# A change to a kernel

A Trainium2 kernel in raw Bass for eight cores. Each change is traced through the code before it is run; then its result is given, and at the end why.

## The inputs

From the reference program:

~~~python
D_MODEL = 1024
BATCH = 8
SEQ = 2048
DEPTH = 1
N_MEM = 256
CONV_DIM = 512
CONV_WIDTH = 31
N_HEADS = 8
N_KV_HEADS = 2
HEAD_DIM = 64
WINDOW = 128
BLOCK = 128
N_MEM_HEADS = 4
MEM_HEAD_DIM = 128
N_BUCKETS = 32
MAX_DISTANCE = 128
N_BRANCHES = 3
D_FF = int(math.ceil(8 * D_MODEL / 3 / 256)) * 256
DEEPNORM_ALPHA = (2 * DEPTH) ** 0.25
DEEPNORM_BETA = (8 * DEPTH) ** -0.25
LN_EPS = 1e-5
NEG_INF = -1e30
ATTN_Q_DIM = N_HEADS * HEAD_DIM
KV_DIM = N_KV_HEADS * HEAD_DIM
MEM_DIM = N_MEM_HEADS * MEM_HEAD_DIM
IN_WIDTHS = (2 * CONV_DIM, ATTN_Q_DIM, KV_DIM, KV_DIM, MEM_DIM, N_BRANCHES * D_MODEL)
IN_DIM = sum(IN_WIDTHS)
kernel_name = "hybrid_conv_window_gqa_memory_encoder"
def setup_inputs(seed: int = 0) -> dict:
    key = jax.random.key(seed)
    ks = jax.random.split(key, 24)
    f32 = jnp.float32
    L = DEPTH
    def nrm(k, shape, scale):
        return jax.random.normal(k, shape, f32) * scale
    beta = DEEPNORM_BETA
    return {
        "x": nrm(ks[0], (BATCH, SEQ, D_MODEL), 1.0),
        "mem": nrm(ks[1], (BATCH, N_MEM, D_MODEL), 1.0),
        "rel_bias": nrm(ks[2], (N_BUCKETS, N_HEADS), 0.5),
        "w_in": nrm(ks[3], (L, D_MODEL, IN_DIM), D_MODEL ** -0.5),
        "b_gate": nrm(ks[4], (L, N_BRANCHES * D_MODEL), 0.1),
        "conv_dw_w": nrm(ks[5], (L, CONV_WIDTH, CONV_DIM), CONV_WIDTH ** -0.5),
        "conv_dw_b": nrm(ks[6], (L, CONV_DIM), 0.02),
        "conv_ln_g": 1.0 + nrm(ks[7], (L, CONV_DIM), 0.02),
        "conv_ln_b": nrm(ks[8], (L, CONV_DIM), 0.02),
        "w_conv_out": nrm(ks[9], (L, CONV_DIM, D_MODEL), beta * CONV_DIM ** -0.5),
        "attn_sink": nrm(ks[10], (L, N_HEADS), 0.5),
        "w_attn_out": nrm(ks[11], (L, ATTN_Q_DIM, D_MODEL), beta * ATTN_Q_DIM ** -0.5),
        "w_mem_kv": nrm(ks[12], (L, D_MODEL, 2 * MEM_DIM), D_MODEL ** -0.5),
        "w_mem_out": nrm(ks[13], (L, MEM_DIM, D_MODEL), beta * MEM_DIM ** -0.5),
        "w_o": nrm(ks[14], (L, D_MODEL, D_MODEL), beta * D_MODEL ** -0.5),
        "ln1_g": 1.0 + nrm(ks[15], (L, D_MODEL), 0.02),
        "ln1_b": nrm(ks[16], (L, D_MODEL), 0.02),
        "w_ffn_in": nrm(ks[17], (L, D_MODEL, 2 * D_FF), D_MODEL ** -0.5),
        "w_ffn_out": nrm(ks[18], (L, D_FF, D_MODEL), beta * D_FF ** -0.5),
        "ln2_g": 1.0 + nrm(ks[19], (L, D_MODEL), 0.02),
        "ln2_b": nrm(ks[20], (L, D_MODEL), 0.02),
    }
~~~

## The kernel

This version passes the check below. Parts that the changes do not touch are left out, as marked.

~~~python
import math
import numpy as np
import concourse.bass as bass
import concourse.mybir as mybir
from concourse.bass_utils import run_bass_kernel_spmd
F32 = mybir.dt.float32
BF16 = mybir.dt.bfloat16
ALU = mybir.AluOpType
AF = mybir.ActivationFunctionType
D = 1024
T = 2048
NMEM = 256
# ... lines 13 to 29 left out
class Eng:
# ... lines 31 to 39 left out
    def wait(self, deps):
        for tok in _flat(deps):
            if tok[0] == "E":
                _, src, v = tok
# ... lines 44 to 48 left out
                if self.plan is not None:
                    self.eng.wait_ge(src.sem, src.vmap[v])
            else:
                sem, val = tok
# ... lines 53 to 57 left out
    def run(self, fn, deps=(), inc=True):
        self.wait(deps)
        ins = fn()
        if inc:
            self.v += 1
            if self.plan is None or self.v in self.plan[self.name]:
                ins.then_inc(self.sem, 1)
                self.real += 1
                self.vmap[self.v] = self.real
            return ("E", self, self.v)
        return None
    def tok(self):
        return ("E", self, self.v)
class Slot:
# ... lines 72 to 74 left out
    def tok(self):
        return (self.sem, self.count)
# ... lines 77 to 85 left out
def _build(plan):
    nc = bass.Bass("TRN2", target_bir_lowering=False)
    def din(name, shape):
        return nc.dram_tensor(name, list(shape), F32, kind="ExternalInput").ap()
    x_d = din("x", [T, D])
    xt_d = din("xt", [128, 4, 8, 512])
    memt_d = din("memt", [128, 8, NMEM])
    rbp_d = din("rbp", [32, 8])
    sinkp_d = din("sinkp", [1, 8])
    onehot_d = din("onehot", [32, 512])
    relvalid_d = din("relvalid", [1, 512])
    bgate_d = din("bgate", [128, 24])
    dwsc_d = din("dwsc", [128, 128])
    cvec_d = din("cvec", [128, 12])
    w_glu_d = din("w_glu", [128, 4, 2, 8, 128])
    w_q_d = din("w_q", [128, 8, 512])
# ... lines 102 to 108 stand in the diff
    w_f2_d = din("w_f2", [128, 22, D])
    ln1_d = din("ln1", [2, D])
    ln2_d = din("ln2", [2, D])
    out_d = nc.dram_tensor("out", [T, D], F32, kind="ExternalOutput").ap()
    gexp_d = nc.dram_tensor("gexp_scratch", [8, 512], BF16, kind="Internal")
    u_d = nc.dram_tensor("u_scratch", [128, 4, T + 48], BF16, kind="Internal")
    w1b_d = nc.dram_tensor("w1_bf16_cache", [22, 128, 4, 4, 128], BF16, kind="Internal").ap()
    y_d = nc.dram_tensor("y_scratch", [T, D], F32, kind="Internal").ap()
    pe = Eng(nc, nc.tensor, "pe", plan)
    act = Eng(nc, nc.scalar, "act", plan)
    dve = Eng(nc, nc.vector, "dve", plan)
    pool = Eng(nc, nc.gpsimd, "pool", plan)
    sp = Eng(nc, nc.sync, "sp", plan)
    engines = [pe, act, dve, pool, sp]
# ... lines 123 to 126 left out
    def dma(e, out, in_, slot, deps=()):
        e.wait(deps)
        e.eng.dma_start(out=out, in_=in_).then_inc(slot.sem, 16)
        slot.count += 16
        return slot.tok()
    ARENA = nc.alloc_sbuf_tensor("arena", [128, int(203.75 * KB) // 2], BF16)
    def V(kb, shape, dt=BF16, p0=0):
        esz = 2 if dt == BF16 else 4
        n = 1
        for s in shape[1:]:
            n *= s
        off = int(round(kb * KB))
        a = ARENA[p0:p0 + shape[0], off // 2: off // 2 + (n * esz) // 2]
        if dt != BF16:
            a = a.bitcast(dt)
        if len(shape) >= 3:
            names = "abcdefg"[:len(shape) - 1]
            pat = "p (" + " ".join(names) + ") -> p " + " ".join(names)
            a = a.rearrange(pat, **{nm: shape[i + 1] for i, nm in enumerate(names[:-1])})
        return a
# ... lines 147 to 149 left out
    bgate = nc.alloc_sbuf_tensor("bgate_sb", [128, 24], F32)
# ... lines 151 to 155 left out
    stt = nc.alloc_sbuf_tensor("stt", [128, 4, 4], F32)
    mvt = nc.alloc_sbuf_tensor("mvt", [128, 4, 4], F32)
    hsum = nc.alloc_sbuf_tensor("hsum", [128, 2, 16], F32)
    eps_t = nc.alloc_sbuf_tensor("eps_t", [128, 3], F32)
    rs16 = nc.alloc_sbuf_tensor("rs16", [128, 32], F32)
# ... lines 161 to 163 left out
    ps = nc.alloc_psum_tensor("ps", [128, 8, 512], F32)
    psb = ps[:].bitcast(BF16)
    class Banks:
# ... lines 167 to 181 left out
        def alloc(self, n=1):
            if self.split:
                return self._take((self.pairs if n == 2 else self.singles).pop(0), n)
            if n == 2 and self.ptr % 2:
                self.ptr = (self.ptr + 1) % 8
            b = self.ptr
            self.ptr = (self.ptr + n) % 8
            return self._take(b, n)
        def release(self, b, tok, n=1):
            for i in range(n):
                self.free[b + i].append(tok)
                self.busy[b + i] = False
            if self.split:
                (self.pairs if n == 2 else self.singles).append(b)
# ... lines 196 to 198 left out
    banks = Banks()
    def bank2(b):
        return ps[:, b:b + 2, :].rearrange("p a b -> p (a b)")
    def mm(out, lhsT, rhs, start, stop, deps=(), inc=False, onto=False):
        return pe.run(lambda: nc.tensor.matmul(out, lhsT, rhs, start=start, stop=stop, skip_group_check=onto), deps, inc)
    xT = V(0, [128, 4, 8, 512])
# ... lines 205 to 208 left out
    UW = T + 48
    U0 = V(68, [128, 4, UW])
    qT = V(84.5, [128, 4, T])
    qmT = V(100.5, [128, 4, T])
# ... lines 213 to 247 left out
    def load(out, in_, deps=(), e=None, name="ld"):
        return dma(e or pool, out, in_, new_slot(name), deps)
    t_glu, t_xt = {}, [[None] * 2 for _ in range(4)]
# ... lines 251 to 285 left out
    t_bg = dve.run(lambda: nc.vector.tensor_scalar(
# ... lines 287 to 309 left out
    def group8(lhs, rhs, k, deps, out=None):
        b, dd = banks.alloc(1)
        for kc in range(8):
            tk = mm(ps[:, b, :], lhs(kc), rhs(kc), kc == 0, kc == 7,
                    [dd, deps, t_xt[k][0]] if kc == 0 else [t_xt[k][kc // 4]], inc=(kc == 7))
        return b, tk
    t_u, t_q, t_k, t_v, t_qm = {}, {}, {}, {}, {}
# ... lines 317 to 320 left out
        b, tk = group8(lambda kc: wglu[:, c, 1, kc, :], lambda kc: xT[:, k, kc, :], k, [t_glu[c, 1]])
# ... lines 322 to 329 left out
        b, tk = group8(lambda kc: wglu[:, c, 0, kc, :], lambda kc: xT[:, k, kc, :], k, [t_glu[c, 0]])
        r, t = gpend.pop((k, c))
        t_u[k, c] = dve.run(lambda: nc.vector.scalar_tensor_tensor(
            out=U0[:, c, 32 + k * 512:32 + (k + 1) * 512], in0=th2[r], scalar=1.0, in1=ps[:, b, :],
            op0=ALU.add, op1=ALU.mult), [tk, t])
# ... lines 335 to 339 left out
        b, tk = group8(lambda kc: wq[:, kc, h * 128:(h + 1) * 128], lambda kc: xT[:, k, kc, :], k, [t_wq])
# ... lines 341 to 343 left out
        b, tk = group8(lambda kc: wkv[:, kc, 0:128], lambda kc: xT[:, k, kc, :], k, [t_wkv])
        t_k[k] = evac(kT[:, k * 512:(k + 1) * 512], ps[:, b, :], [tk])
        banks.release(b, t_k[k])
    def p_v(k):
        b, dd = banks.alloc(1)
# ... lines 349 to 356 left out
        b, tk = group8(lambda kc: wqm[:, kc, h * 128:(h + 1) * 128], lambda kc: xT[:, k, kc, :], k, [t_wqm])
# ... lines 358 to 361 left out
    def p_mk(h):
        b, dd = banks.alloc(1)
        for kc in range(8):
# ... lines 365 to 368 left out
    def p_mv(mc):
        b, dd = banks.alloc(1)
        for kc in range(8):
# ... lines 372 to 389 left out
    def setup_bias():
        b, dd = banks.alloc(1)
# ... lines 392 to 403 left out
    def setup_rev():
        for kb in range(3):
            src = bass.AP(Brev.tensor, Brev[:, 0, kb * 128 + 127:kb * 128 + 128].offset,
# ... lines 407 to 429 left out
    def uq_issue(i):
        k, c = cunits[i]
        r3 = i % 3
        deps = [uq_free[r3], btab["st"], btab["cw"]] + [ud_tok[kk, c] for kk in range(max(k - 1, 0), min(k + 2, 4))]
        for r in range(4):
            lo = 32 + 512 * k - 15 + r
            src = bass.AP(u_d, c * UW + lo, [[4 * UW, 32], [32 * 4 * UW, 4], [1, 540]])
            uq_tok[i] = dma(sp, UQr[r3][32 * r:32 * r + 32, :, 0:540], src, uq_slot[r3], deps)
    cst = {"cv": [[], [], [], []], "h": [[], [], [], []], "q": [[], [], [], []], "tr": [], "row": [], "bfree": [], "sp": []}
    t_sT = {}
    def conv_steps(k):
        steps = []
        S = {}
        def conv_c(c):
            i = 4 * k + c
            assert len(t_mv) == 2
            b, dd = banks.alloc(1)
            for jg in range(8):
                for j in range(4):
                    tk = mm(ps[32 * j:32 * j + 32, b, :], cw[:, c, j * 8 + jg, :], UQr[i % 3][:, j, 4 * jg:4 * jg + 512],
                            jg == 0, jg == 7, [dd, btab["cw"], uq_tok[i]] if jg == 0 and j == 0 else (),
                            inc=(jg == 7 and j == 3))
# ... lines 452 to 461 left out
        def stats():
            b, dd = banks.alloc(1)
# ... lines 464 to 474 left out
            t1 = dve.run(lambda: nc.vector.tensor_scalar(
                out=mv[:, 0:4], in0=ps[:, b, 0:4], scalar1=1.0 / 512, scalar2=None, op0=ALU.mult), [t_b, cst["sp"]])
            t2 = dve.run(lambda: nc.vector.tensor_scalar(
                out=ex, in0=ps[:, b, 4:8], scalar1=1.0 / 512, scalar2=LN_EPS, op0=ALU.mult, op1=ALU.add), [t_b])
            banks.release(b, t2)
            t3 = dve.run(lambda: nc.vector.tensor_tensor(out=tmp, in0=mv[:, 0:4], in1=mv[:, 0:4], op=ALU.mult), [t1])
            S["v"] = dve.run(lambda: nc.vector.tensor_tensor(out=ex, in0=ex, in1=tmp, op=ALU.subtract), [t2, t3])
        def split():
# ... lines 483 to 486 left out
            for i in range(3):
                o = sp3[:].rearrange("p b (s i) -> p i s b", s=2)[:, i]
                src = v if i == 0 else r
# ... lines 490 to 494 left out
        def tr():
            b, dd = banks.alloc(1)
# ... lines 497 to 502 left out
        def bcast():
            b, dd = banks.alloc(2)
# ... lines 505 to 512 left out
        def fin(c):
            t_z1 = dve.run(lambda: nc.vector.tensor_tensor(out=cvs[c], in0=cvs[c], in1=rstdb, op=ALU.mult), [S["z0", c]])
            cst["bfree"] = [t_z1]
            def fin_th():
# ... lines 517 to 519 left out
                t_th = act.run(lambda: nc.scalar.activation(
# ... lines 521 to 549 left out
    t_oT = {}
    def w_S(n, kb):
# ... lines 552 to 554 left out
        b, dd = banks.alloc(2)
# ... lines 556 to 563 left out
        t_p = act.run(lambda: nc.scalar.activation(flat, bank2(b), AF.Exp, scale=0.125), [tk, PTw_free[rp], btab["t"]])
        banks.release(b, t_p, 2)
        def mult():
# ... lines 567 to 570 left out
    def w_V(n):
        res = wst["S", n]
        assert otm_free[n % 2] is not None
        b, dd = banks.alloc(2)
        for g in range(2):
            for h in range(4):
                for i, (kblk, rp, t_b) in enumerate(res):
                    tk = mm(ps[:, b + g, h * 128: h * 128 + 65], PTw[rp][:, g, h * 128:(h + 1) * 128],
                            vaug[:, kblk, g, :], i == 0, i == len(res) - 1,
                            [t_b, dd, t_v[kblk // 4], t_vones] if g + h == 0 else (),
                            inc=(g == 1 and h == 3 and i == len(res) - 1))
# ... lines 582 to 598 left out
    def w_T(n):
        b, dd = banks.alloc(1)
# ... lines 601 to 603 left out
        for c4 in range(4):
            t_tr = pe.run(lambda: nc.tensor.transpose(
# ... lines 606 to 608 left out
        src = psb[:, b, 0:512].rearrange("p (a b) -> p a b", a=4)
        t_oT[n] = dve.run(lambda: nc.vector.tensor_copy(qT[:, :, n * 128:(n + 1) * 128], src), [t_tr])
# ... lines 611 to 628 left out
    t_omT = {}
    scale_m = 1.0 / math.sqrt(128.0)
    def m_S(u):
        tt, h = munits[u]
        r = u % 2
        b, dd = banks.alloc(2)
# ... lines 635 to 640 left out
    def m_V(u):
        tt, h = munits[u]
# ... lines 643 to 645 left out
        b, dd = banks.alloc(2)
# ... lines 647 to 656 left out
        den = bass.AP(pst, base + 128, [[pstr, 128], [512, 2], [256, 2]])
        num = bass.AP(pst, base, [[pstr, 128], [512, 2], [256, 2], [1, 128]])
        t_rc = dve.run(lambda: nc.vector.reciprocal(dn[:, 0:4].rearrange("p (a b) -> p a b", a=2), den), [tk])
        rd_b = bass.AP(mdn, dn[:, 0:1].offset, [[mdn[:].ap[0][0], 128], [2, 2], [1, 2], [0, 128]])
        t_o = dve.run(lambda: nc.vector.tensor_tensor(
            out=omtm[r].rearrange("p (a b) c -> p a b c", a=2), in0=num, in1=rd_b, op=ALU.mult), [t_rc, om_free[r]])
        banks.release(b, t_o, 2)
        mst["V", u] = t_o
        om_free[r] = None
    def m_T(u):
        tt, h = munits[u]
        r = u % 2
        t_o = mst.pop(("V", u))
        b, dd = banks.alloc(1)
        for tbl in range(4):
            t_tr = pe.run(lambda: nc.tensor.transpose(
                psb[:, b, tbl * 128:(tbl + 1) * 128], omtm[r][:, tbl, :], ident_bf[:]),
                [t_o, dd, t_ident] if tbl == 0 else (), inc=(tbl == 3))
        om_free[r] = [t_tr]
        t_omT[u] = evac(qmT[:, h, tt * 512:(tt + 1) * 512], psb[:, b, 0:512], [t_tr])
        banks.release(b, t_omT[u])
    mdn = nc.alloc_sbuf_tensor("mdn", [128, 2, 4], F32)
    def m_steps(u):
        def s():
            if u < 16:
                m_S(u)
        def v():
            if 1 <= u <= 16:
# ... lines 685 to 696 stand in the diff
    def load_wg(dp, deps):
        r = dp % 2
        for b in range(3):
            t_wg[dp, b] = load(wgs[r][:, b], w_g_d[:, dp, b], deps)
            if b == 0:
                t_wo_[dp] = load(wos[r], w_out_d[:, dp])
    def cache_w1(n):
        j0 = w1c["j"]
        w1c["j"] = min(22, j0 + n)
# ... lines 706 to 720 stand in the diff
            gb[r], ps[:, bk, :], AF.Tanh, bias=bgate[:, b * 8 + dc:b * 8 + dc + 1], scale=0.5), [tk, gb_free[r], t_bg])
        banks.release(bk, t)
        c_state[b] = (r, t)
    def c_out(dp, tt, dci, b):
        wo = wos[dp % 2]
        if b == 0:
            src = lambda kc: U0[:, kc, 512 * tt:512 * tt + 512]
            dep = [t_sT[tt, c] for c in range(4)]
        elif b == 1:
            src = lambda kc: qT[:, kc, 512 * tt:512 * tt + 512]
            dep = [t_oT[n] for n in range(4 * tt, 4 * tt + 4)]
        else:
            src = lambda kc: qmT[:, kc, 512 * tt:512 * tt + 512]
            dep = [t_omT[u] for u in range(4 * tt, 4 * tt + 4)]
        bk, dd = banks.alloc(1)
        for kc in range(4):
            tk = mm(ps[:, bk, :], wo[:, b, kc, dci * 128:(dci + 1) * 128], src(kc), kc == 0, kc == 3,
                    [dd, t_wo_[dp], dep] if kc == 0 else (), inc=(kc == 3))
        r, t = c_state[b]
        t_y = dve.run(lambda: nc.vector.scalar_tensor_tensor(
            out=gb[r], in0=gb[r], scalar=1.0, in1=ps[:, bk, :], op0=ALU.add, op1=ALU.mult), [tk, t])
        banks.release(bk, t_y)
        c_state["y", b] = t_y
        c_state["last"] = tk
        if b == 1:
            r0 = c_state[0][0]
            c_state["s"] = pool.run(lambda: nc.gpsimd.tensor_tensor(out=gb[r0], in0=gb[r0], in1=gb[r], op=ALU.add),
                                    [c_state["y", 0], t_y])
            gb_free[r] = [c_state["s"]]
        elif b == 2:
            r0 = c_state[0][0]
            t_mg[dp, tt, dci] = pool.run(lambda: nc.gpsimd.tensor_tensor(
                out=merged[dp][:, dci, tt * 512:(tt + 1) * 512], in0=gb[r0], in1=gb[r], op=ALU.add), [c_state["s"], t_y])
            gb_free[r0] = [t_mg[dp, tt, dci]]
            gb_free[r] = [t_mg[dp, tt, dci]]
    def c_main(dp, tt):
        out = []
        for dci in range(2):
            for b in range(3):
# ... lines 760 to 765 stand in the diff
        for ch in order:
            queues[ch][at[ch]][1]()
            at[ch] += 1
            tick()
        assert all(at[k] == len(queues[k]) for k in queues)
    def straight(items):
        for _, f in items:
            f()
            tick()
    def g_list(k, cs=range(4)):
        return [it for c in cs for it in ((1.7, lambda c=c: g_gate(k, c)), (1.7, lambda c=c: g_a(k, c)))]
    def q_list(k):
# ... lines 778 to 782 left out
    def run(fn):
        return (0.0, fn)
    def cat(ls):
        return [x for l in ls for x in l]
    W = [w_steps(n) for n in range(17)]
    M = [m_steps(u) for u in range(17)]
    CV = [conv_steps(k) for k in range(4)]
    for k in (1, 2):
        CV[k].insert(-3, CV[k + 1].pop(0))
    straight(g_list(0, [0]))
    setup_bias()
    t_wq = load(wq, w_q_d)
    t_wkv = load(wkv, w_kv_d)
    t_wqm = load(wqm, w_qm_d)
    t_memt = load(memT, memt_d)
    t_wmk = [load(wmk[:, i], w_mkv_d[:, i]) for i in range(2)]
    load_xt(2)
    load_xt(3)
    straight(g_list(0, [1]) + [run(setup_cw)] + g_list(1, [0, 1]) +
          g_list(0, [2]) + g_list(1, [2]) + g_list(0, [3]) + g_list(1, [3]))
    for i in range(3):
        uq_load(i)
    straight(q_list(0) + [run(setup_rev)] + kv_list(0) + q_list(1) + kv_list(1))
    mkv = [(0.9, lambda h=h: p_mk(h)) for h in range(4)] + [(1.7, lambda mc=mc: p_mv(mc)) for mc in range(2)]
    wg_slot = [new_slot("wga") for _ in range(3)]
    wos_slot = new_slot("wosa")
# ... lines 809 to 815 stand in the diff
            assert (3, 3) in t_q
            t_wo_[0] = dma(pool, wos[0][:, b], w_out_d[:, 0, b], wos_slot, [pe.tok()])
        return (2.0, go, lambda: (3, 3) in t_q)
    def load_b():
        load_wg(1, [[t_sT[3, c] for c in range(4)]])
# ... lines 821 to 826 stand in the diff
    while due:
        tick()
# ... lines 829 to 836 stand in the diff
    x1b = [V(62 + 2 * i, [128, D]) for i in range(3)]
    w2 = [V(68 + 2 * j, [128, D]) for j in range(22)]
    actT = [V(116.5 + 2 * j, [128, 1024]) for j in range(20)] + [V(54, [128, 1024]), V(56, [128, 1024])]
    w1s = [V(o, [128, 7, 4, 128]) for o in (32, 39, 46, 186.5)]
    TU = [V(168.5 + 2 * i, [128, 512], F32) for i in range(3)]
# ... lines 842 to 859 stand in the diff
    e_state = {}
    a_tok = {}
# ... lines 862 to 868 stand in the diff
            w1_tok[u] = dma(sp, w1s[u % 4][:, 0:4], w1b_d[u % 22], w1_slot[u % 4], [w1_free[u % 4], w1_raw[u % 22]])
# ... lines 870 to 896 stand in the diff
        st = stt[:, k % 4, :]
        return act.run(lambda: nc.scalar.activation(junk, buf, AF.Square, accum_out=st[:, 1:2]), deps)
    def ln_tiny(t_st, k, sum_ap, ei):
        st = stt[:, k % 4, :]
        mv = mvt[:, k % 4, :]
        t1 = dve.run(lambda: nc.vector.tensor_scalar(
            out=mv[:, 0:1], in0=sum_ap, scalar1=1.0 / D, scalar2=None, op0=ALU.mult), [t_st])
        t2 = dve.run(lambda: nc.vector.scalar_tensor_tensor(
            out=mv[:, 1:2], in0=mv[:, 0:1], scalar=mv[:, 0:1], in1=eps_t[:, ei:ei + 1],
            op0=ALU.mult, op1=ALU.subtract), [t1, t_eps])
        return dve.run(lambda: nc.vector.scalar_tensor_tensor(
            out=mv[:, 1:2], in0=st[:, 1:2], scalar=1.0 / D, in1=mv[:, 1:2], op0=ALU.mult, op1=ALU.subtract), [t2])
    def ln_rstd(t3, k, out):
        return pool.run(lambda: nc.gpsimd.tensor_tensor(
            out=out, in0=mvt[:, k % 4, 1:2], in1=eps_t[:, 2:3], op=ALU.pow), [t3, t_eps])
    def ln_center(buf, tab, k, deps):
        return dve.run(lambda: nc.vector.scalar_tensor_tensor(
            out=buf, in0=buf, scalar=mvt[:, k % 4, 0:1], in1=tab, op0=ALU.subtract, op1=ALU.mult), deps)
    def ln_scale(buf, dst, rs, tab, deps):
        return dve.run(lambda: nc.vector.scalar_tensor_tensor(
            out=dst, in0=buf, scalar=rs, in1=tab, op0=ALU.mult, op1=ALU.add), deps)
    def ln_scale_ap(buf, rs, tab, deps):
        t = act.run(lambda: nc.scalar.activation(buf, buf, AF.Identity, scale=rs), deps)
        return pool.run(lambda: nc.gpsimd.tensor_tensor(out=buf, in0=buf, in1=tab, op=ALU.add), [t])
    d_state = {}
    t_x1T = [None] * 16
    def d_mm(tb, mid=lambda: None):
        bO, dO = banks.alloc(2)
        for half in range(2):
            for kc in range(8):
                tk = mm(ps[:, bO + half, :], merged[kc // 2][:, kc % 2, tb * 128:(tb + 1) * 128],
                        w_o_sb[:, kc, half * 512:(half + 1) * 512], kc == 0, kc == 7,
                        [dO, t_wo] + [t_mg[dp, tb // 4, i] for dp in range(4) for i in range(2)]
                        if (half == 0 and kc == 0) else (), inc=(half == 1 and kc == 7))
            if half == 0:
                mid()
        d_state["mm", tb] = (bO, tk)
    def d_H(tb):
        bO, tk = d_state.pop(("mm", tb))
        xb = X1[tb]
        t_h = dve.run(lambda: nc.vector.scalar_tensor_tensor(
            out=xb, in0=xb, scalar=2.0 * ALPHA, in1=bank2(bO), op0=ALU.mult, op1=ALU.add,
            accum_out=hsum[:, 0, tb:tb + 1]), [tk, t_x[tb]])
# ... lines 940 to 946 stand in the diff
        d_state["mean", tb] = act.run(lambda: nc.scalar.activation(mv[:, 0:1], sm, AF.Identity, scale=1.0 / D))
        t1 = act.run(lambda: nc.scalar.activation(mv[:, 1:2], sm, AF.Square, scale=1.0 / D))
        t2 = act.run(lambda: nc.scalar.activation(
            mv[:, 3:4], stt[:, tb % 4, 1:2], AF.Identity, bias=eps_t[:, 1:2], scale=1.0 / D), [d_state["st", tb]])
        t3 = pool.run(lambda: nc.gpsimd.tensor_tensor(out=mv[:, 1:2], in0=mv[:, 3:4], in1=mv[:, 1:2], op=ALU.subtract), [t1, t2])
# ... lines 952 to 964 stand in the diff
        r = tb % 3
        t_cb = d_state.pop(("cb", tb))
        bT, dT = banks.alloc(1)
        for kc in range(8):
            t_tr = pe.run(lambda: nc.tensor.transpose(
                psb[:, bT, kc * 128:(kc + 1) * 128], x1b[r][:, kc * 128:(kc + 1) * 128], ident_bf[:]),
                [t_cb, dT] if kc == 0 else (), inc=(kc == 7))
        x1b_free[r] = [t_tr]
        d_state["tr", tb] = (bT, t_tr)
# ... lines 974 to 980 stand in the diff
    hb_free = [[], [], []]
    hb_tok = {}
    def e_start():
        e_state["dep"] = pe.tok()
# ... lines 985 to 1001 stand in the diff
    def f1_operands(u):
        P, v = u // 22, u % 22
        return (P, v // 2, v % 2, w1s[u % 4], x1T[:, P, 0, 0:4, :], x1T[:, P, 0, 4:8, :],
                x1T[:, P, 1, 0:4, :], x1T[:, P, 1, 4:8, :])
    def prod(b, W, form, rhs, first, deps):
        for kc in range(4):
            tk = mm(ps[:, b, :], W[:, form, kc, :], rhs[:, kc, :], first and kc == 0, kc == 3,
                    deps if kc == 0 else (), inc=(kc == 3), onto=not first)
        return tk
    def grab(buf, b, deps):
        return act.run(lambda: nc.scalar.copy(buf, ps[:, b, :]), deps)
    def plus(buf, b, deps):
        return dve.run(lambda: nc.vector.tensor_tensor(out=buf, in0=buf, in1=ps[:, b, :], op=ALU.add), deps)
    def silu(buf, src, deps):
        return act.run(lambda: nc.scalar.activation(buf, src, AF.Silu), deps)
    def times(dst, up, gate, deps, eng=None):
        if eng is None:
            return pool.run(lambda: nc.gpsimd.tensor_tensor(out=dst, in0=up, in1=gate, op=ALU.mult), deps)
        return dve.run(lambda: nc.vector.tensor_tensor(out=dst, in0=up, in1=gate, op=ALU.mult), deps)
    def f1_period(cur, prev, fill=lambda: None, part=None, extra=lambda: None):
        new = cur is not None and cur not in unit
        if cur is not None:
            load_w1(cur + 2)
            P, i, up, W, A11, A12, A21, A22 = f1_operands(cur)
            n = i % 2
            free = t_free.setdefault(("u",) if up else ("g", n), {})
# ... lines 1028 to 1032 left out
        if prev is not None:
# ... lines 1034 to 1037 left out
            sa = sa_tok[Pq]
# ... lines 1039 to 1041 left out
        if new:
            y, dy = banks.alloc(1)
# ... lines 1044 to 1053 left out
        if prev is not None:
            z, dz = banks.alloc(1)
# ... lines 1056 to 1119 left out
    def f2_last(tb):
# ... lines 1121 to 1126 left out
        st, mv = stt[:, tb % 4, :], mvt[:, tb % 4, :]
        tok = []
# ... lines 1129 to 1142 left out
        t1 = dve.run(lambda: nc.vector.tensor_scalar(
            out=mv[:, 0:1], in0=sm[0], scalar1=sm[1], scalar2=1.0 / D, op0=ALU.add, op1=ALU.mult), [t_h])
        t2 = dve.run(lambda: nc.vector.scalar_tensor_tensor(
            out=mv[:, 1:2], in0=mv[:, 0:1], scalar=mv[:, 0:1], in1=eps_t[:, 0:1],
            op0=ALU.mult, op1=ALU.subtract), [t1, t_eps])
        t3 = dve.run(lambda: nc.vector.tensor_scalar(
            out=st[:, 3:4], in0=sq[0], scalar1=sq[1], scalar2=1.0 / D, op0=ALU.add, op1=ALU.mult), t_sq)
        t3 = dve.run(lambda: nc.vector.tensor_tensor(out=mv[:, 1:2], in0=st[:, 3:4], in1=mv[:, 1:2], op=ALU.subtract), [t2, t3])
        t_rs = ln_rstd(t3, tb, rs16[:, 16 + tb:17 + tb])
        t_y = [ln_center(xb[:, lo:lo + 512], ln2t[0][:, lo:lo + 512], tb, [t_sq, t1]) for lo in (0, 512)]
        for i, lo in enumerate((0, 512)):
            t_ln = ln_scale(xb[:, lo:lo + 512], xb[:, lo:lo + 512], rs16[:, 16 + tb:17 + tb], ln2t[1][:, lo:lo + 512], [t_rs, t_y[i]])
            dma(sp, out_d[tb * 128:(tb + 1) * 128, lo:lo + 512], xb[:, lo:lo + 512], s_out[r], [t_ln])
    def f2_block(tb, hooks={}):
        r = tb % 3
        bO, tk = f2_mm(tb, hooks)
# ... lines 1159 to 1164 left out
        t3 = ln_tiny(t_st2, tb, hsum[:, 1, tb:tb + 1], 0)
        t_rs2 = ln_rstd(t3, tb, rs16[:, 16 + tb:17 + tb])
        def rows():
            t_y = ln_center(xb, ln2t[0], tb, [t3, e_state["ln2"]])
            t_ln = ln_scale(xb, xb, rs16[:, 16 + tb:17 + tb], ln2t[1], [t_rs2, t_y])
# ... lines 1170 to 1179 left out
    def d_lines(t, lo, hi):
        while y_pend:
            y_pend.pop(0)()
# ... lines 1183 to 1189 left out
    def d_rows(t, lo, hi):
        while y_pend:
            y_pend.pop(0)()
# ... lines 1193 to 1197 left out
        d_lines(t, lo, hi)
        d_rows(t, lo, hi)
    def f1_begin(u, second=False):
        f1_period(u, None, part="second" if second else "head")
    for tb in range(16):
        if tb == 15:
            tg0 = [t_silu, c_done, g_done, [x1_free[i] for i in range(4)]]
            e_start()
            f1_begin(0)
            d_mm(15, lambda: f1_begin(0, True))
        else:
            d_mm(tb)
# ... lines 1210 to 1215 stand in the diff
            d_chain(tb - 6, 8, 16)
    for u in range(22):
        t = 10 + u // 2
        f1_period(u, u - 1 if u else None, extra=(lambda: d_rows(t, 8, 16)) if u % 2 else lambda: None)
        if u % 2:
            d_lines(t, 8, 16)
        load_w2(u)
    def f1_drain(u, tb):
        f2_jobs[tb] = f2_mms(tb)
        def fill():
            for _ in range(5):
                f2_jobs[tb][1].pop(0)()
        f1_period(None, u, fill)
    f1_drain(21, 0)
    load_w1(24)
    load_w1(25)
    f1_done = [e_state["mm"]]
    for i in range(2):
        e_state["ln2"] = load(ln2t[i], bass.AP(ln2_d.tensor, D * i, [[0, 128], [1, D]]), f1_done, sp)
    hb_free[0] = [x1_free[15]]
    hb_free[2] = x1b_free
    for P in range(2):
        if P == 0:
            e_sums(1, [e_state["mm"]])
# ... lines 1240 to 1242 left out
        for tb in range(8 * P, 8 * P + 8):
# ... lines 1244 to 1258 left out
    sp.wait([s.tok() for s in s_out])
    return nc, {e.name: set(e.needed) for e in engines}
def _t5_bucket_np(rel):
    half, max_exact = 16, 8
    base = np.where(rel > 0, half, 0)
    n = np.abs(rel)
    nf = np.maximum(n, 1).astype(np.float32)
    large = max_exact + (np.log(nf / np.float32(max_exact)) / np.float32(math.log(128 / max_exact))
                         * np.float32(half - max_exact)).astype(np.int32)
    large = np.minimum(large, half - 1)
    return base + np.where(n < max_exact, n, large)
def _consts():
    j = np.arange(512)
    rel = j - 255
    valid = (np.abs(rel) <= 128) & (j < 511)
    bucket = _t5_bucket_np(rel.astype(np.int32))
    onehot = np.zeros((32, 512), np.float32)
    onehot[bucket[valid], j[valid]] = 1.0
    relvalid = valid.astype(np.float32)[None, :]
    return onehot, relvalid
def prepare_inputs(inputs):
    f = lambda a: np.ascontiguousarray(np.asarray(a, dtype=np.float32))
    onehot, relvalid = _consts()
    w_in = np.asarray(inputs["w_in"][0], np.float32)
    w_glu = w_in[:, :1024].reshape(8, 128, 2, 4, 128).transpose(1, 3, 2, 0, 4)
# ... lines 1284 to 1290 stand in the diff
    w_o = np.asarray(inputs["w_o"][0], np.float32).reshape(8, 128, 1024).transpose(1, 0, 2)
    w1 = np.asarray(inputs["w_ffn_in"][0], np.float32).reshape(2, 4, 128, 2, 11, 2, 128)
    w_f1 = np.stack([w1[0, :, :, :, :, 0], w1[0, :, :, :, :, 1], w1[1, :, :, :, :, 1], w1[1, :, :, :, :, 0]], 0)
    w_f1 = w_f1.transpose(4, 3, 2, 0, 1, 5).reshape(22, 128, 4, 4, 128)
    w_f2 = np.asarray(inputs["w_ffn_out"][0], np.float32).reshape(22, 128, 1024).transpose(1, 0, 2)
    dww = np.asarray(inputs["conv_dw_w"][0], np.float32)
    dwp = np.concatenate([dww, np.zeros((1, 512), np.float32)], 0)
    dwsc = dwp.reshape(8, 4, 4, 4, 32).transpose(1, 4, 2, 3, 0).reshape(128, 128)
    cv = np.stack([np.asarray(inputs[k][0], np.float32).reshape(4, 128).T
                   for k in ("conv_dw_b", "conv_ln_g", "conv_ln_b")], 1).reshape(128, 12)
    shared = {
        "rbp": f(inputs["rel_bias"]),
        "sinkp": f(np.asarray(inputs["attn_sink"][0])[None, :]),
        "onehot": onehot, "relvalid": relvalid,
        "bgate": f(np.asarray(inputs["b_gate"][0]).reshape(24, 128).T),
        "dwsc": f(dwsc), "cvec": f(cv),
        "w_glu": f(w_glu), "w_q": f(w_q), "w_kv": f(w_kv), "w_qm": f(w_qm), "w_mkv": f(w_mkv),
        "w_g": f(w_g), "w_out": f(w_out), "w_o": f(w_o), "w_f1": f(w_f1), "w_f2": f(w_f2),
        "ln1": f(np.stack([np.asarray(inputs["ln1_g"][0]), np.asarray(inputs["ln1_b"][0])], 0)),
        "ln2": f(np.stack([np.asarray(inputs["ln2_g"][0]), np.asarray(inputs["ln2_b"][0])], 0)),
    }
    x = np.asarray(inputs["x"], np.float32)
    mem = np.asarray(inputs["mem"], np.float32)
    xt = x.reshape(8, 4, 512, 8, 128).transpose(0, 4, 1, 3, 2)
    memt = mem.reshape(8, NMEM, 8, 128).transpose(0, 3, 2, 1)
    return [dict(shared, x=np.ascontiguousarray(x[b]), xt=f(xt[b]), memt=f(memt[b])) for b in range(8)]
# ... lines 1317 to 1321 left out
~~~

## The check

Each version is built for the chip and then run in the instruction-level simulator with its race detector on. The run must end, and the outputs must be finite and agree with the reference within bounds. A version can fail by a data race, a semaphore race, a deadlock, NaN or inf, wrong values, a read of memory that it has not written, or a refusal by the build. The simulator fills memory that was never written with NaN and refuses most reads of bytes that still belong to an earlier tile. The race detector takes semaphore waits and drains, with what follows from them, as order. Queue order serves between TensorE's matmuls and transposes, except in the row-tile case below; on another engine it does not order a compute instruction's write after an earlier compute instruction's read, whatever the distance. It also counts as data races, when nothing orders them, two engines on one PSUM bank and 32-partition quadrant, reads included; two matmuls from different row tiles of one tiling mode into one bank and quadrant; and two Pool instructions in which different Q7 cores both read or both write the same 16 partitions, the cores being counted from each operand's start partition. A wait on an engine's compute instruction covers its earlier compute instructions. Most reads of SBUF or PSUM bytes last written under another tensor's name are refused, padding included.

## Change 1, to the kernel above

~~~diff
--- before.py
+++ after.py
@@ -102,7 +102,7 @@
     w_kv_d = din("w_kv", [128, 8, 256])
     w_qm_d = din("w_qm", [128, 8, 512])
     w_mkv_d = din("w_mkv", [128, 2, 8, 512])
-    w_g_d = din("w_g", [128, 4, 3, 8, 256])
+    w_g_d = din("w_g", [128, 4, 3, 4, 4, 128])
     w_out_d = din("w_out", [128, 4, 3, 4, 256])
     w_o_d = din("w_o", [128, 8, D])
     w_f1_d = din("w_f1", [22, 128, 4, 4, 128])
@@ -685,12 +685,13 @@
                 m_V(u - 1)
         return ([(1.0, s)] if u < 16 else []) + ([(1.0, v)] if u else [])
     merged = [V(54, [128, 2, T]), V(116.5, [128, 2, T]), V(124.5, [128, 2, T]), V(132.5, [128, 2, T])]
-    wgs = [V(32, [128, 3, 8, 256]), V(175.75, [128, 3, 8, 256])]
+    wgs = [V(o, [128, 3, 4, 4, 128]) for o in (32, 175.75)]
     wos = [V(48, [128, 3, 4, 256]), V(187.75, [128, 3, 4, 256])]
     gb = [V(44 + 2 * i, [128, 512], F32) for i in range(2)] + [V(62 + 2 * i, [128, 512], F32) for i in range(3)]
     gb_free = [[] for _ in range(5)]
     t_wg, t_wo_ = {}, {}
     c_state = {"i": 0}
+    WSLOT = ((0, 1), (3, 2))
     t_mg = {}
     w1c = {"j": 0}
     w1_raw = {}
@@ -706,15 +707,28 @@
         t = load(w1b_d[j0:w1c["j"]], w_f1_d[j0:w1c["j"]], [pe.tok()])
         for j in range(j0, w1c["j"]):
             w1_raw[j] = t
-    def fold(buf, dep):
-        G = buf.rearrange("p s k c -> p s (k c)")
-        t1 = dve.run(lambda: nc.vector.tensor_tensor(out=G[:, 4:6, :], in0=G[:, 1:3, :], in1=G[:, 0:2, :], op=ALU.subtract), [dep])
-        t2 = dve.run(lambda: nc.vector.tensor_tensor(out=G[:, 6, :], in0=G[:, 2, :], in1=G[:, 4, :], op=ALU.subtract), [t1])
-        return dve.run(lambda: nc.vector.tensor_tensor(out=G[:, 1, :], in0=G[:, 3, :], in1=G[:, 6, :], op=ALU.subtract), [t2])
+    def fold(raw, sums, dep):
+        B, S = (a.rearrange("p s k c -> p s (k c)") for a in (raw, sums))
+        t1 = dve.run(lambda: nc.vector.tensor_tensor(out=S[:, 0:2, :], in0=B[:, 1:3, :], in1=B[:, 0:2, :], op=ALU.subtract), [dep])
+        t2 = dve.run(lambda: nc.vector.tensor_tensor(out=S[:, 2, :], in0=B[:, 2, :], in1=S[:, 0, :], op=ALU.subtract), [t1])
+        return dve.run(lambda: nc.vector.tensor_tensor(out=B[:, 1, :], in0=B[:, 3, :], in1=S[:, 2, :], op=ALU.subtract), [t2])
+    def halves(P, A):
+        return [A[:, P, i, 4 * j:4 * j + 4, :] for i in range(2) for j in range(2)]
+    def token_sums(A, S, deps):
+        A11, A12, A21, A22 = A
+        tok = [None] * 5
+        def sub(i, out, a, b, need, op=ALU.subtract):
+            f = "p k t -> p (k t)"
+            tok[i] = dve.run(lambda: nc.vector.tensor_tensor(
+                out=out.rearrange(f), in0=a.rearrange(f), in1=b.rearrange(f), op=op), need)
+        return tok, [lambda: sub(1, S[:, 0], A21, A22, deps, ALU.add),
+                     lambda: sub(2, S[:, 1], S[:, 0], A11, [tok[1]]),
+                     lambda: sub(3, A21, A11, A21, [tok[1]]),
+                     lambda: sub(4, S[:, 2], A12, S[:, 1], [tok[2]])]
     def c_gate(dp, tt, dci, b):
         dc = 2 * dp + dci
         wg = wgs[dp % 2]
-        bk, tk = group8(lambda kc: wg[:, b, kc, dci * 128:(dci + 1) * 128], lambda kc: xT[:, tt, kc, :], tt, [t_wg[dp, b]])
+        bk, tk = group8(lambda kc: wg[:, b, WSLOT[kc // 4][dci], kc % 4, :], lambda kc: xT[:, tt, kc, :], tt, [t_wg[dp, b]])
         r = c_state["i"] % 5
         c_state["i"] += 1
         t = act.run(lambda: nc.scalar.activation(
@@ -760,6 +774,102 @@
                 out.append((1.7, lambda dci=dci, b=b: c_gate(dp, tt, dci, b)))
                 out.append((0.85, lambda dci=dci, b=b: c_out(dp, tt, dci, b)))
         return out
+    xh = xT.rearrange("p (q i) k t -> p q i k t", q=2)
+    SG = [V(140.5, [128, 3, 4, 512]), V(156.5, [128, 3, 4, 512])]
+    sg_tok, sg_steps = [None, None], [None, None]
+    WS = {(dp, b): V(o, [128, 3, 4, 128]) for dp, at in ((1, (152.5, 172.5, 193.75)), (2, (152.5, 172.5, 193.75)), (3, (48, 172.5, 51)))
+          for b, o in enumerate(at)}
+    t_ws = {}
+    tiles = []
+    c_pend = []
+    def sums_begin(Q, deps):
+        sg_tok[Q], sg_steps[Q] = token_sums(halves(Q, xh), SG[Q], deps)
+    def fold_wg(dp, b, deps):
+        t_ws[dp, b] = fold(wgs[dp % 2][:, b], WS[dp, b], [t_wg[dp, b], deps])
+    def c_unit(dp, Q, b, work):
+        raw, sums, wo = wgs[dp % 2][:, b], WS[dp, b], wos[dp % 2]
+        A11, A12, S3, A22 = halves(Q, xh)
+        S1, S2, S4 = (SG[Q][:, i] for i in range(3))
+        sa = sg_tok[Q]
+        def product(bk, form, rhs, first, deps):
+            for kc in range(4):
+                w = raw[:, form, kc, :] if form < 4 else sums[:, form - 4, kc, :]
+                tk = mm(ps[:, bk, :], w, rhs[:, kc, :], first and kc == 0, kc == 3,
+                        deps if kc == 0 else (), inc=(kc == 3), onto=not first)
+            return tk
+        def branch(i, j):
+            tt = 2 * Q + i
+            src = (U0, qT, qmT)[b]
+            dep = ([t_sT[tt, c] for c in range(4)], [t_oT[n] for n in range(4 * tt, 4 * tt + 4)],
+                   [t_omT[u] for u in range(4 * tt, 4 * tt + 4)])[b]
+            bk, dd = banks.alloc(1)
+            for kc in range(4):
+                tk = mm(ps[:, bk, :], wo[:, b, kc, j * 128:(j + 1) * 128], src[:, kc, 512 * tt:512 * tt + 512], kc == 0, kc == 3,
+                        [dd, t_wo_[dp], dep] if kc == 0 else (), inc=(kc == 3))
+            return bk, tk
+        def copy(bk, tk):
+            buf, free = tiles.pop(0)
+            return buf, act.run(lambda: nc.scalar.copy(buf, ps[:, bk, :]), [tk, free])
+        def plus(buf, bk, deps):
+            return dve.run(lambda: nc.vector.tensor_tensor(out=buf, in0=buf, in1=ps[:, bk, :], op=ALU.add), deps)
+        def tanh(buf, src, j, deps):
+            dc = b * 8 + 2 * dp + j
+            return act.run(lambda: nc.scalar.activation(buf, src, AF.Tanh, bias=bgate[:, dc:dc + 1], scale=0.5), [deps, t_bg])
+        def gated(i, j, buf, t_th, o):
+            bk, tk = o
+            t_y = dve.run(lambda: nc.vector.scalar_tensor_tensor(
+                out=buf, in0=buf, scalar=1.0, in1=ps[:, bk, :], op0=ALU.add, op1=ALU.mult), [tk, t_th])
+            banks.release(bk, t_y)
+            tt = 2 * Q + i
+            if b == 0:
+                c_state[i, j] = (buf, t_y)
+                return
+            acc, t_acc = c_state[i, j]
+            out = acc if b == 1 else merged[dp][:, j, tt * 512:(tt + 1) * 512]
+            t = pool.run(lambda: nc.gpsimd.tensor_tensor(out=out, in0=acc, in1=buf, op=ALU.add), [t_acc, t_y])
+            tiles.append((buf, [t]))
+            if b == 1:
+                c_state[i, j] = (acc, t)
+            else:
+                t_mg[dp, tt, j] = t
+                tiles.append((acc, [t]))
+        x, dx = banks.alloc(1)
+        k11, t1 = copy(x, product(x, 0, A11, True, [dx, t_wg[dp, b], t_xt[2 * Q:2 * Q + 2]]))
+        last = [f() for f in c_pend[:1]]
+        y, dy = banks.alloc(1)
+        t_c = plus(k11, y, [product(y, 3, A12, True, [dy]), t1])
+        banks.release(y, t_c)
+        for f in c_pend[1:]:
+            f(*last)
+        del c_pend[:]
+        th11 = tanh(k11, k11, 0, [t_c])
+        o11 = branch(0, 0)
+        k12, t_u = copy(x, product(x, 6, S2, False, [t1, t_ws[dp, b], sa[2]]))
+        z, dz = banks.alloc(1)
+        t5 = product(z, 4, S1, True, [dz, sa[1]])
+        o22 = branch(1, 1)
+        gated(0, 0, k11, th11, o11)
+        for f in work:
+            f()
+        k22, t3 = copy(x, product(x, 5, S3, False, [t_u, sa[3]]))
+        t_c22 = plus(k22, z, [t5, t3])
+        th22 = tanh(k22, k22, 1, [t_c22])
+        gated(1, 1, k22, th22, o22)
+        o21 = branch(1, 0)
+        o12 = branch(0, 1)
+        k21, free = tiles.pop(0)
+        th21 = tanh(k21, ps[:, x, :], 0, [product(x, 1, A22, False, [t3]), free])
+        banks.release(x, th21)
+        t_p = product(z, 2, S4, False, [t_c22, sa[4]])
+        t_c12 = plus(k12, z, [t_p, t_u])
+        banks.release(z, t_c12)
+        gated(1, 0, k21, th21, o21)
+        c_pend.append(lambda: tanh(k12, k12, 1, [t_c12]))
+        c_pend.append(lambda th: gated(0, 1, k12, th, o12))
+        return t_p
+    def c_flush():
+        gated = c_pend.pop()
+        gated(c_pend.pop()())
     def in_order(order, **queues):
         queues = {k: [it for it in q if it[1] is not None] for k, q in queues.items()}
         at = dict.fromkeys(queues, 0)
@@ -809,7 +919,7 @@
     def wg_drip(b, i):
         def go():
             assert (3, 3) in t_u
-            t_wg[0, b] = dma(pool, wgs[0][:, b, 2 * i:2 * i + 2], w_g_d[:, 0, b, 2 * i:2 * i + 2], wg_slot[b], [pe.tok()])
+            t_wg[0, b] = dma(pool, wgs[0][:, b, i], w_g_d[:, 0, b, i], wg_slot[b], [pe.tok()])
         return (1.0, go, lambda: (3, 3) in t_u)
     def wos_drip(b):
         def go():
@@ -821,6 +931,15 @@
         cache_w1(3)
     mains = (qm_list(0) + qm_list(1) + mkv + q_list(2) + kv_list(2) + g_list(2) + g_list(3) + q_list(3) + kv_list(3) +
              qm_list(2) + qm_list(3) + c_main(0, 0) + c_main(0, 1) + c_main(0, 2) + c_main(0, 3))
+    def behind(item, fn):
+        return (item[0], lambda: (item[1](), fn()))
+    def sums_now(i):
+        assert len(t_sT) >= 15
+        if i == 0:
+            sums_begin(0, [pe.tok()])
+        sg_steps[0][i]()
+    for at, fn in ((-12, lambda: sums_now(0)), (-9, lambda: sums_now(1)), (-6, lambda: fold_wg(1, 0, [sg_tok[0][1]])), (-3, lambda: sums_now(2))):
+        mains[at] = behind(mains[at], fn)
     in_order(ORDER, a=mains, w=cat(W), m=cat(M), t=[(0.3, lambda n=n: w_T(n)) for n in range(16)],
              u=[(0.3, lambda u=u: m_T(u)) for u in range(16)], c=cat(CV), g=[wg_drip(b, i) for b in range(3) for i in range(4)],
              o=[wos_drip(b) for b in range(3)], b=[(1.0, load_b)], k=[(1.0, lambda: cache_w1(1))] * 8)
@@ -829,8 +948,9 @@
     banks.merge()
     w_o_sb = V(140.5, [128, 8, D])
     ln1t = V(193.75, [128, 2, D], F32)
+    t_ln1 = [None, None]
     ln2t = [V(0, [128, D], F32), V(12, [128, D], F32)]
-    X1 = [V(o, [128, D], F32) for o in (156.5, 160.5, 164.5, 172.5)] + [V(68 + 4 * i, [128, D], F32) for i in range(12)]
+    X1 = [V(o, [128, D], F32) for o in (8, 12, 156.5, 160.5)] + [V(68 + 4 * i, [128, D], F32) for i in range(12)]
     HB = [V(o, [128, D], F32) for o in (112, 58, 62)]
     x1T = V(0, [128, 2, 2, 8, 512])
     SA = V(156.5, [128, 3, 4, 512])
@@ -842,18 +962,30 @@
     TG = [V(174.5 + 2 * i, [128, 512], F32) for i in range(6)]
     junk = V(201.75, [128, D])
     a_done = pe.tok()
-    for i in range(2):
-        gb[i] = V(168.5 + 2 * i, [128, 512], F32)
-        gb_free[i] = [gb_free[i], a_done]
+    s_done = [t_sT[3, c] for c in range(4)]
+    tiles.extend((V(o, [128, 512], F32), [a_done, s_done]) for o in (168.5, 170.5, 197.75, 199.75, 201.75))
+    tiles.extend((gb[i], gb_free[i]) for i in (3, 2, 1, 4))
     cache_w1(4)
-    t_ln1 = load(ln1t, bass.AP(ln1_d.tensor, 0, [[0, 128], [D, 2], [1, D]]), [a_done, t_sT[3, 3]], sp)
     load_wg(2, [pe.tok()])
     cache_w1(4)
-    straight(cat([c_main(1, tt) for tt in range(4)]))
-    load_wg(3, [pe.tok()])
-    t_wo = load(w_o_sb, w_o_d, [a_done])
-    cache_w1(3)
-    straight(cat([c_main(2, tt) for tt in range(4)]))
+    def load_ln1(i, deps):
+        t_ln1[i] = load(ln1t[:, i, :], bass.AP(ln1_d.tensor, D * i, [[0, 128], [1, D]]), deps, sp)
+    sums_begin(1, [a_done])
+    for dp in (1, 2):
+        for Q in range(2):
+            for b in range(3):
+                u_done = pe.tok()
+                work = []
+                if Q == 0 and b < 2:
+                    work.append(lambda: fold_wg(dp, b + 1, [u_done, s_done]))
+                if Q == 1 and b == 2:
+                    work.append(lambda: fold_wg(dp + 1, 0, [u_done]))
+                if dp == 1 and Q == 0:
+                    work += (sg_steps[0][3:], sg_steps[1][0:2], sg_steps[1][2:])[b]
+                c_unit(dp, Q, b, work)
+        if dp == 1:
+            load_wg(3, [pe.tok()])
+            cache_w1(3)
     dp2_done = pe.tok()
     w1_tok = {}
     s_w2 = new_slot("w2")
@@ -862,7 +994,7 @@
     w2_tok = {}
     def load_w2(j):
         w2_tok[j] = load(w2[j], w_f2_d[:, j, :], x1_free[4 + j // 2])
-    w1_free = [[dp2_done], [dp2_done, gb_free[0]], [dp2_done, gb_free[1]], []]
+    w1_free = [[dp2_done], [dp2_done, gb_free[0]], [], []]
     w1_slot = [new_slot("w1") for _ in range(4)]
     def load_w1(u):
         if u < 44 and u not in w1_tok:
@@ -870,27 +1002,36 @@
     def fold_w1(u):
         if u < 44 and u not in w1_folded:
             w1_folded.add(u)
-            w1_tok[u] = fold(w1s[u % 4], w1_tok[u])
+            w1_tok[u] = fold(w1s[u % 4][:, 0:4], w1s[u % 4][:, 4:7], w1_tok[u])
     w1_folded = set()
     t_x, x1_st, x1_free = {}, {}, {}
     x_slot = [new_slot("x") for _ in range(16)]
     st_slot = [new_slot("st") for _ in range(16)]
     def load_x(tb, deps):
         t_x[tb] = dma(sp, X1[tb], x_d[tb * 128:(tb + 1) * 128, :], x_slot[tb], deps)
-    for u in range(3):
+    load_ln1(0, [dp2_done])
+    for u in range(2):
         load_w1(u)
-    for tb in range(3):
-        load_x(tb, [dp2_done])
-    straight(c_main(3, 0))
-    for u in range(3):
-        straight(c_main(3, u + 1))
-        fold_w1(u)
+    for b in range(3):
+        u_done = pe.tok()
+        c_unit(3, 0, b, [lambda: fold_wg(3, b + 1, [u_done])] if b < 2 else [])
+    q0_done = pe.tok()
+    t_wo = load(w_o_sb, w_o_d, [q0_done])
+    for tb in range(2):
+        load_x(tb, [q0_done])
+    for b in range(3):
+        c_unit(3, 1, b, [lambda: fold_w1(b)] if b < 2 else [])
+    c_flush()
     c_done = pe.tok()
-    g_done = t_mg[3, 3, 1]
+    g_done = t_mg[3, 2, 1]
+    w1_free[2] = [c_done, g_done]
     w1_free[3] = [c_done, g_done]
-    for tb in (3, *range(4, 16)):
+    load_x(2, [c_done])
+    load_ln1(1, [c_done, g_done])
+    for tb in range(3, 16):
         load_x(tb, [c_done, g_done])
-    load_w1(3)
+    for u in (2, 3):
+        load_w1(u)
     t_silu = act.run(lambda: nc.scalar.activation(dnt[:, 0, 0:1], eps_t[:, 0:1], AF.Silu), [c_done, t_eps])
     x1b_free = [[g_done], [g_done], [g_done]]
     def ln_stats(buf, deps, k):
@@ -940,7 +1081,7 @@
         banks.release(bO, t_h, 2)
         d_state["h", tb] = t_h
     def d_S(tb):
-        d_state["st", tb] = ln_stats(X1[tb], [d_state.pop(("h", tb)), c_done, d_state.get(("st", tb - 1))], tb)
+        d_state["st", tb] = ln_stats(X1[tb], [d_state.pop(("h", tb)), c_done, g_done, d_state.get(("st", tb - 1))], tb)
     def d_small(tb):
         mv = mvt[:, tb % 4, :]
         sm = hsum[:, 0, tb:tb + 1]
@@ -952,13 +1093,13 @@
         d_state["rs", tb] = ln_rstd(t3, tb, rs16[:, tb:tb + 1])
     y_pend = []
     def d_Y(tb):
-        d_state["y", tb] = ln_center(X1[tb], ln1t[:, 0, :], tb, [d_state["mean", tb], d_state["st", tb], t_ln1])
+        d_state["y", tb] = ln_center(X1[tb], ln1t[:, 0, :], tb, [d_state["mean", tb], d_state["st", tb], t_ln1[0]])
         def store():
             x1_st[tb] = dma(sp, y_d[tb * 128:(tb + 1) * 128, :], X1[tb], st_slot[tb], [d_state["y", tb]])
         y_pend.append(store)
     def d_C(tb):
         r = tb % 3
-        t_ln = ln_scale(X1[tb], x1b[r], rs16[:, tb:tb + 1], ln1t[:, 1, :], [d_state["rs", tb], d_state["y", tb], x1b_free[r]])
+        t_ln = ln_scale(X1[tb], x1b[r], rs16[:, tb:tb + 1], ln1t[:, 1, :], [d_state["rs", tb], d_state["y", tb], x1b_free[r], t_ln1[1]])
         d_state["cb", tb] = t_ln
         x1_free[tb] = [x1_st[tb], t_ln]
     def d_Tpe(tb):
@@ -974,7 +1115,8 @@
     def d_Tev(tb):
         bT, t_tr = d_state.pop(("tr", tb))
         t_x1T[tb] = act.run(lambda: nc.scalar.copy(
-            x1T[:, tb // 8, (tb // 4) % 2, :, (tb % 4) * 128:(tb % 4 + 1) * 128], psb[:, bT, :].rearrange("p (a b) -> p a b", a=8)), [t_tr])
+            x1T[:, tb // 8, (tb // 4) % 2, :, (tb % 4) * 128:(tb % 4 + 1) * 128], psb[:, bT, :].rearrange("p (a b) -> p a b", a=8)),
+            [t_tr, [x1_free[i] for i in range(2)] if 4 <= tb < 8 else None])
         banks.release(bT, t_x1T[tb])
     s_out = [new_slot("out") for _ in range(3)]
     hb_slot = [new_slot("hb") for _ in range(3)]
@@ -985,17 +1127,9 @@
         hb_free[1] = [e_state["dep"]]
     sa_tok = {}
     def e_sums(P, deps):
-        A11, A12 = x1T[:, P, 0, 0:4, :], x1T[:, P, 0, 4:8, :]
-        A21, A22 = x1T[:, P, 1, 0:4, :], x1T[:, P, 1, 4:8, :]
-        def sub(out, a, b, d=(), op=ALU.subtract):
-            f = "p k t -> p (k t)"
-            return dve.run(lambda: nc.vector.tensor_tensor(
-                out=out.rearrange(f), in0=a.rearrange(f), in1=b.rearrange(f), op=op), d)
-        t1 = sub(SA[:, 0], A21, A22, [t_x1T[8 * P:8 * P + 8], deps], ALU.add)
-        t2 = sub(SA[:, 1], SA[:, 0], A11, [t1])
-        t3 = sub(A21, A11, A21)
-        t4 = sub(SA[:, 2], A12, SA[:, 1], [t2])
-        sa_tok[P] = [None, t1, t2, t3, t4]
+        sa_tok[P], steps = token_sums(halves(P, x1T), SA, [t_x1T[8 * P:8 * P + 8], deps])
+        for f in steps:
+            f()
     t_free = {}
     unit = {}
     silu12 = []
@@ -1210,6 +1344,8 @@
         if tb == 13:
             e_sums(0, [c_done] + [x1_free[i] for i in range(4)])
         d_H(tb)
+        if tb == 1:
+            fold_w1(2)
         if 1 <= tb <= 12:
             d_chain(tb - 1, 0, 8)
         elif tb > 13:
@@ -1284,7 +1420,9 @@
     w_q = w_in[:, 1024:1536].reshape(8, 128, 2, 4, 64).transpose(1, 0, 3, 2, 4).reshape(128, 8, 512)
     w_kv = w_in[:, 1536:1792].reshape(8, 128, 256).transpose(1, 0, 2)
     w_qm = w_in[:, 1792:2304].reshape(8, 128, 512).transpose(1, 0, 2)
-    w_g = w_in[:, 2304:].reshape(8, 128, 3, 4, 256).transpose(1, 3, 2, 0, 4)
+    wg = w_in[:, 2304:].reshape(2, 4, 128, 3, 4, 2, 128)
+    w_g = np.stack([wg[0, :, :, :, :, 0], wg[0, :, :, :, :, 1], wg[1, :, :, :, :, 1], wg[1, :, :, :, :, 0]], 0)
+    w_g = w_g.transpose(2, 4, 3, 0, 1, 5)
     outs = np.stack([np.asarray(inputs[k][0], np.float32) for k in ("w_conv_out", "w_attn_out", "w_mem_out")], 0)
     w_out = outs.reshape(3, 4, 128, 4, 256).transpose(2, 3, 0, 1, 4)
     w_mkv = np.asarray(inputs["w_mem_kv"][0], np.float32).reshape(8, 128, 2, 512).transpose(1, 2, 0, 3)
~~~

### Trace

1. Hunks in order.
   - `w_g_d` becomes `[128, 4, 3, 4, 4, 128]`, and `wgs` keeps its addresses with four weight quarters. `WSLOT` is new.
   - `fold` takes separate raw and sum views. `halves` and `token_sums` are factored out.
   - `c_gate` indexes by `WSLOT`.
   - New: `xh`, `SG`, `WS`, `tiles`, `c_pend`, `c_unit` and `c_flush`, with banks x, y, z and branch banks.
   - `wg_drip` is re-cut, and four items near the end of `mains` gain sums or a fold.
   - `X1[0..3]` moves, `ln1t` is loaded by rows, and dp 1 to 3 run through `c_unit`.
   - `w1_free`, `fold_w1`, the x loads, `g_done`, `d_S`, `d_Y`, `d_C`, `d_Tev` and `e_sums` are adjusted. The host packing of `w_g` changes.

2. Host packing. `reshape(2, 4, 128, 3, 4, 2, 128)` is (K half, kc, p, branch, dp, column half, c). After the stack the axes are (form, kc, p, b, dp, c), and `transpose(2, 4, 3, 0, 1, 5)` gives p, dp, b, form, kc, c, as declared. Forms 0 to 3 are B11, B12, B22, B21. `WSLOT = ((0, 1), (3, 2))` picks B11/B12 for kc below 4 and B21/B22 above. `wg_drip` copies form i, with i from 0 to 3 on one slot per branch, so the last token covers all four. dp 0 is unchanged in value.

3. Is the seven-product algebra right? `fold` gives S0 = B12-B11, S1 = B22-B12, S2 = B22-S0, and raw slot 1 = B21-S2. `token_sums` gives S1 = A21+A22, S2 = S1-A11, S3 = A11-A21 (in place over A21), S4 = A12-S2.
   - k11 is A11·B11 + A12·B21.
   - x then gains S2·form 6, and k12 copies it. x gains S3·form 5, and k22 adds z = S1·form 4.
   - x gains A22·slot 1 for k21. z gains S4·B22, and k12 adds z.
   - These are the four Winograd blocks with correct signs, since slot 1 holds the negated T4.

   The token and column indices (i, j) match the branches (0,0), (1,1), (1,0), (0,1).

4. Does the in-place work overwrite something still wanted? `c_main` has 12 items, so `mains[-12]` is the first of `c_main(0, 3)`. All of TensorE's reads of token blocks 0 and 1 through dp 0 are then issued, and `sums_begin(0, [pe.tok()])` covers them. The overwrite of A21 comes at `mains[-3]` after `tok[1]`. For Q = 1 it follows `a_done`. Slot 1 is written by the last fold instruction, whose token is `t_ws`; `t_ws` is waited before form 6, hence before form 1. It closes.

5. PSUM in one unit. Form 6 into x waits `t1`, form 5 waits `t_u`, and form 1 waits `t3`: each ScalarE read of x ends before the next write. z's second product waits `t_c22`. The accumulation starts x and z once each, with `onto` afterwards. No other group opens in those banks, so the Trainium skill's rule that a first matmul clears the bits of the whole bank does no harm. Allocation takes 7 banks a unit: x=p, y=p+1, o11=p+2, z=p+3, o22=p+4, o21=p+5, o12=p+6. The next x is p+7 and the next y is p. Only o12 stays held, and the pending closure releases it before the third allocation. No busy bank is taken.

6. Do the nine tiles suffice? After b = 0 four are accumulators. In b = 1, k11 and k12 bring the use to six; each `gated` then returns one before the next pop. The peak stays near six. Every tile re-enters with its Pool token, and Pool reads it last. `c_state[0, 1]` of a new Q is replaced only after the old pending merge has read it. `c_flush` pops the merge, then calls the tanh and passes its token.

7. Address lives of the weight sums (3 KiB each).
   - `WS[3, 0]` is 48 to 51 KiB, over `wos[0]` (branch 0 at 48, 1 at 50, 2 at 52). It is folded during dp 2, Q 1, b 2. Is `wos[0]` still read? Only branch 2, at 52 to 54; `u_done` covers branches 0 and 1.
   - `WS[3, 2]` at 51 to 54 is folded in dp 3, b = 1, after all of dp 2.
   - `WS[2, 0]` reuses 152.5 after `u_done` of the last unit of dp 1, past branch 0.
   - `WS[1, 1]` and `WS[1, 2]` wait `s_done` too.

8. Later tenants.
   - `w_o_sb`, 140.5 to 156.5, covers `SG[0]` and `WS[2, 0]`; it waits `q0_done`.
   - `X1[0]` and `X1[1]`, 8 to 16, cover xT block 1; they also wait `q0_done`.
   - `X1[2]` and `X1[3]` lie on `SG[1]` (156.5 to 168.5) and wait `c_done`.
   - ln1 row 0, 193.75 to 197.75, needs only dp 2's `WS` gone. Row 1 lies on tiles 197.75 and 199.75 and waits `c_done, g_done`; `t_ln1[1]` reaches `d_C`.
   - `junk` shares the tile at 201.75, and `d_S` now adds `g_done`. Is `t_mg[3, 2, 1]` the last Pool merge? `c_flush` issues (i, j) = (0, 1) of Q 1, which is tt 2, so yes.

9. `x1T` writes for tb 4 to 7 fall on 8 to 16 KiB, where `X1[0]` and `X1[1]` sit. `d_Tev` waits `x1_free[0..1]`, the y stores included. tb 0 to 3 fall on 0 to 8, whose PE readers are earlier in PE order. `SA` waits `x1_free` of blocks 0 to 3, as printed.

10. w1 buffers. `w1s[1]`, 39 to 46, overlaps only `gb[0]`, which is not among the tiles; `gb_free[0]` is waited. `w1s[2]`, 46 to 53, overlaps `gb[1]` and `WS[3, *]` and waits `c_done, g_done`. `fold_w1(2)` at tb 1 follows its load.

11. Queue order. Pool's `load_wg(3, [pe.tok()])` and `t_wo` block Pool only on PE work already issued, and that work needs no later Pool merge. SP's waits are on earlier PE work as well. No cycle appears.

12. Which tenants `SG[0]` displaces at `mains[-12]` is in left-out lines. The printed guards are `assert len(t_sT) >= 15` and the PE token. `fold_wg(1, 0)` waits for `t_wg[1, 0]`, whose load waits all `t_sT[3, c]`. `SG[1]` is written after the fold in unit (1, 0, 0), which made VectorE wait `s_done`.

13. Nothing printed fails. The riskiest access is the early write of `SG[0]` and of A21 while attention work may be interleaved; the `pe.tok()` in `sums_begin` closes what is visible. The forecast is a pass, with a residual race risk in the unseen layout.

Verdict before the run: it passes the check (chance of passing: 77 in 100).

### Result

The version passed the check. It also gave the right result on a Trainium2 chip.

## Why change 1 passed

A near version failed with a data race:

~~~text
RaceCondition: Single-core race (core 0)
WRITE(arena) without proper synchronization with prior op READ(arena) which is Pool instruction #144, but this WRITE is only synchronized with Pool instructions through #139.
Prior Instruction I-5933 :  PL TensorTensor out=[dt.bfloat16@arena_set+70912:[[104320, 128], [1, 512]]] in=[dt.float32@arena_set+16896:[[52160, 128], [1, 512]], dt.float32@arena_set+51648:[[52160, 128], [1, 512]]] op=AluOpType.add  update:S[sem_pool]++1
[cut]
~~~

From that version to this one:

~~~diff
--- before.py
+++ after.py
@@ -1082,5 +1082,5 @@
         d_state["h", tb] = t_h
     def d_S(tb):
-        d_state["st", tb] = ln_stats(X1[tb], [d_state.pop(("h", tb)), c_done, d_state.get(("st", tb - 1))], tb)
+        d_state["st", tb] = ln_stats(X1[tb], [d_state.pop(("h", tb)), c_done, g_done, d_state.get(("st", tb - 1))], tb)
     def d_small(tb):
         mv = mvt[:, tb % 4, :]
~~~

The weakest place is the byte reuse at 201.75 KiB. The change makes it a tile in `tiles`, while `junk = V(201.75, [128, D])` stays there as the output of the Square in `ln_stats`.

The rule, from the check and the message: the detector needs order from a wait or an explicit drain, or from what follows from them, between a Pool compute instruction's read and a later instruction's write of the same bytes.

The near version's `d_S` waited `c_done` but not `g_done`. Its prior op, I-5933, decodes exactly. Output element 70912 in bf16 is 138.5 KiB, which is `merged[3]`, j = 1, tt = 2. The float32 inputs at elements 16896 and 51648 are 66 KiB (`gb[4]`) and 201.75 KiB. That is the merge issued by `c_flush`. The writing instruction is cut, but it is likely the first Square into `junk`.

`c_done` is a PE token and does not cover this merge; the message has the write ordered after Pool only through #139. The early blocks do not bring it either: `d_mm` waits `t_mg` of `tb // 4`, so tt 2 is waited only from tb = 8. `X1[0]` and `X1[1]` load behind `q0_done`, and `X1[2]` behind `c_done`.

This version adds `g_done`, and `g_done = t_mg[3, 2, 1]` names that very merge, the last one on Pool. Before the change no tile lay at 201.75.

The trace in hindsight. The forecast was right. Step 8 decided it: it names `junk` on the tile at 201.75, the added `g_done`, and checks that `t_mg[3, 2, 1]` is the last merge. The near run bears that out. Step 13 ranked the early `SG[0]` write as riskiest instead, a write that the passing run clears.

Step 10 is false in "overlaps only `gb[0]`": `wgs[0]` runs from 32 to 44 KiB, so `w1s[1]` at 39 to 46 covers 5 KiB of it as well; `dp2_done` closes that. Its "`WS[3, *]`" is too wide: `w1s[2]` at 46 to 53 meets `WS[3, 0]` and `WS[3, 2]`, while `WS[3, 1]` lies at 172.5. Step 11 leaves out that SP also waits on a Pool merge, `g_done`, before ln1 row 1 and the later x loads; that merge is already issued, so no cycle follows.

Step 12 rested on left-out lines for what `SG[0]` displaces. The result settles that doubt, and the unseen-layout race risk in step 13, for the simulator; the stated chip run gave right values.

To carry over. When a change adds a scratch tile at an address that a later phase already uses, check that the later write waits for the last reader on every engine. A TensorE token does not cover a Pool merge that follows it.
